# Adding a small early output store (`e0+1`) to the sync engine's DMA stream

A Trainium2 kernel in Tile, reviewed for correctness before it was run.

## The reference

~~~python
import numpy as np
def setup_inputs():
    batch, m, k, n = 16, 512, 1024, 768
    return {
        "x": np.random.randn(batch, m, k).astype(np.float32),
        "weight": np.random.randn(k, n).astype(np.float32),
        "scale": np.float32(0.1),
        "add_value": np.random.randn(batch, m, n).astype(np.float32),
    }
def reference(x: np.ndarray, weight: np.ndarray, scale: float,
              add_value: np.ndarray) -> np.ndarray:
    return (scale * np.matmul(x, weight) + add_value).astype(np.float32)
import numpy as _np_drawn
_drawn = setup_inputs
def setup_inputs():
    _np_drawn.random.seed(67363958)
    return _drawn()
~~~

## The kernel before

This version passed the check below.

~~~python
from contextlib import ExitStack
import concourse.bass as bass
import concourse.tile as tile
from concourse import mybir
from concourse._compat import with_exitstack
P = 128
BLOCKS = ((0, 24), (24, 24), (48, 16))
X_SLOTS = 16
A_SLOTS = 32
W_SLOT = 16
CUT = 512
MM_BUFS = 4
XT_TILES = 4
LANES = 8
VA_BUFS = 2
MOVE = 4
STREAM = """
    x0+4 w0+8 x4+8 a0+8 a8+8 x12+4 x16+8 a16+8 x24+8 a24+8 x32+8 o0+8 o8+8 a32+8 x40+8
    a40+8 x48+8 x56+4 o16+8 o24+8 a48+4 x60+4 a52+4 a56+8 o32+16 o48+4 o52+8 o60+4
"""
def transfers():
    for word in STREAM.split():
        s, n = word[1:].split("+")
        yield word[0], int(s), int(n)
@with_exitstack
def tile_matmul_scale_add_kernel(
    ctx: ExitStack,
    tc: tile.TileContext,
    x: bass.AP,
    weight: bass.AP,
    scale: float,
    add_value: bass.AP,
    out: bass.AP,
):
    nc = tc.nc
    bf16 = mybir.dt.bfloat16
    fp32 = mybir.dt.float32
    x_f = x.flatten_outer_dims()
    add_f = add_value.flatten_outer_dims()
    out_f = out.flatten_outer_dims()
    M, K = x_f.shape
    _, N = weight.shape
    T = M // P
    MOVES = T // MOVE
    KC = K // (2 * P)
    KJ = 2 * KC
    def blocks(flat):
        return [(s, g, flat[P * s:P * (s + g), :].rearrange("(p t) n -> p t n", t=g))
                for s, g in BLOCKS]
    x_v, add_v, out_v = blocks(x_f), blocks(add_f), blocks(out_f)
    w_v = weight.rearrange("(p r) n -> p r n", p=P)
    def rows(view, s, n):
        for first, g, block in view:
            if first <= s and s + n <= first + g:
                return block[:, s - first:s - first + n, :]
        raise ValueError((s, n))
    const = ctx.enter_context(tc.tile_pool(name="const", bufs=1))
    psum = ctx.enter_context(
        tc.tile_pool(name="psum", bufs=1, space=bass.MemoryType.PSUM))
    xs = const.tile([P, X_SLOTS, K], fp32, name="xs")
    ao = const.tile([P, A_SLOTS, N], fp32, name="ao")
    w_bf = const.tile([P, KJ, N], bf16, name="w_bf")
    RUN = K // 4
    va = [const.tile([P, MOVE, 4, RUN], bf16, name=f"va{i}") for i in range(VA_BUFS)]
    xt = const.tile([P, XT_TILES, KC, P], fp32, name="xt")
    mm = psum.tile([P, MM_BUFS, 1024], fp32, name="mm")
    stream = list(transfers())
    lanes = [tc.alloc_semaphore(f"lane{i}") for i in range(LANES)]
    landed = [(lanes[i % LANES], 16 * (i // LANES + 1)) for i in range(len(stream) - 1)]
    by_act, by_pool, pool_go, turned, casts, done, made = (
        tc.alloc_semaphore(name)
        for name in ("by_act", "by_pool", "pool_go", "turned", "casts", "done", "made"))
    TURNED = MOVE * VA_BUFS
    MADE = TURNED + MM_BUFS
    def carriers(op, s, n):
        return [mark for (o, a, k), mark in zip(stream, landed)
                if o == op and a < s + n and s < a + k]
    def slots(op, s, n):
        ring = X_SLOTS if op == "x" else A_SLOTS
        k = s % ring
        assert k + n <= ring
        return slice(k, k + n)
    def engine(eng):
        known = {}
        def need(sem, value):
            if known.get(id(sem), 0) < value:
                eng.wait_ge(sem, value)
                known[id(sem)] = value
        return need
    def transfer(eng, op, s, n):
        if op == "w":
            return eng.dma_start(ao[:, W_SLOT + s:W_SLOT + s + n, :], w_v[:, s:s + n, :])
        if op == "x":
            return eng.dma_start(xs[:, slots(op, s, n), :], rows(x_v, s, n))
        if op == "a":
            return eng.dma_start(ao[:, slots(op, s, n), :], rows(add_v, s, n))
        return eng.dma_start(rows(out_v, s, n), ao[:, slots(op, s, n), :])
    def sync_engine(eng):
        need = engine(eng)
        for (op, s, n), (sem, mark) in zip(stream, landed):
            last = s + n
            if mark > 16:
                need(sem, mark - 16)
            if op == "x" and last > X_SLOTS:
                moved = 8 * -(-(last - X_SLOTS) // MOVE)
                need(by_act, moved)
                need(by_pool, moved)
            if op == "a":
                if s < W_SLOT + KJ <= A_SLOTS and last > W_SLOT:
                    need(casts, KJ)
                if s >= A_SLOTS:
                    for old in carriers("o", s - A_SLOTS, n):
                        need(*old)
            if op == "o":
                need(made, MADE + last)
            transfer(eng, op, s, n).then_inc(sem, 16)
    def mover(eng, copy, parity, count, go=None):
        need = engine(eng)
        if go is None:
            eng.preload_act_table(mybir.ActivationFunctionType.Copy)
        for q in range(MOVES):
            for mark in carriers("x", MOVE * q, MOVE):
                need(*mark)
            if q >= VA_BUFS:
                need(turned, TURNED + MOVE * (q - VA_BUFS + 1))
            if go is not None:
                eng.sem_inc(go, 1)
            k = MOVE * q % X_SLOTS
            src = xs[:, k:k + MOVE, :].rearrange("p i (b k) -> p i b k", b=4)
            for a in (parity, parity + 2):
                for b in range(4):
                    copy(va[q % VA_BUFS][32 * b:32 * b + 32, :, a, :],
                         src[32 * a:32 * a + 32, :, b, :]).then_inc(count, 1)
    def vector_engine(eng):
        need = engine(eng)
        def cast_w(s, n):
            for mark in carriers("w", s, n):
                need(*mark)
            for h in range(s, s + n, 4):
                eng.tensor_copy(w_bf[:, h:h + 4, :], ao[:, W_SLOT + h:W_SLOT + h + 4, :]).then_inc(casts, 4)
        def turn(pair):
            move, half = divmod(pair, 2)
            need(by_act, 8 * (move + 1))
            need(by_pool, 8 * (move + 1))
            if pair > 1:
                need(done, 4 * (pair - 1))
            pairs = va[move % VA_BUFS][:, 2 * half:2 * half + 2, :, :].bitcast(fp32)
            eng.transpose(
                xt[:, 2 * half:2 * half + 2, :, :].rearrange("p i c (a m) -> p i c a m", a=4),
                pairs.rearrange("p i a (k c) -> p i c a k", c=KC),
            ).then_inc(turned, 2)
        def finish(pair):
            for mark in carriers("a", 2 * pair, 2):
                need(*mark)
            need(done, 4 * (pair + 1))
            a = ao[:, slots("a", 2 * pair, 2), :]
            q = 2 * (pair % 2)
            eng.scalar_tensor_tensor(
                a, mm[:, q:q + 2, 0:N], float(scale), a,
                op0=mybir.AluOpType.mult, op1=mybir.AluOpType.add).then_inc(made, 2)
        for op, s, n in stream:
            if op == "w":
                cast_w(s, n)
        turn(0)
        turn(1)
        for pair in range(T // 2):
            finish(pair)
            if pair + 2 < T // 2:
                turn(pair + 2)
    def matmul_again(eng, product, piece, weights, start, stop):
        return eng.add_instruction(mybir.InstMatmult(
            name=nc.get_next_instruction_name(),
            engine=eng.engine,
            ins=[eng.lower_ap(weights), eng.lower_ap(piece)],
            outs=[eng.lower_ap(product)],
            start_tensor_calc=start,
            stop_tensor_calc=stop,
            tile_size=(P, P),
            tile_position=(0, 0),
            ldweights=False,
        ))
    def tensor_engine(eng):
        eng.sem_inc(turned, TURNED)
        eng.sem_inc(made, MADE)
        eng.wait_ge(casts, KJ)
        with eng.Fori(TURNED + 2, TURNED + 2 + T, XT_TILES) as i:
            for q in range(XT_TILES):
                if q % 2 == 0:
                    eng.wait_ge(turned, i + q if q else i)
                    eng.wait_ge(made, i + q if q else i)
                for j in range(KJ):
                    x2 = xt[:, q, j // 2, :].bitcast(bf16).rearrange("p (m r) -> p r m", r=2)
                    piece = x2[:, j % 2, :]
                    flags = dict(start=(j == 0), stop=(j == KJ - 1))
                    eng.matmul(mm[:, q, 0:CUT], piece, w_bf[:, j, 0:CUT], **flags)
                    m = matmul_again(eng, mm[:, q, CUT:N], piece, w_bf[:, j, CUT:N], **flags)
                if q % 2:
                    m.then_inc(done, 4)
    with tc.tile_critical(no_gpsimd_drain=True):
        sync_engine(nc.sync)
        mover(nc.scalar, nc.scalar.copy, 0, by_act)
        mover(nc.gpsimd, nc.gpsimd.tensor_copy, 1, by_pool, pool_go)
        vector_engine(nc.vector)
        tensor_engine(nc.tensor)
    transfer(nc.sync, *stream[-1])
_INS = ['x', 'weight', 'scale', 'add_value']
_OUTS = [((16, 512, 768), 'float32')]
_NUMBERS = {'scale': 0.10000000149011612}
def kernel(**inputs):
    import numpy as _np
    import concourse.bacc as _bacc
    import concourse.tile as _tile
    from concourse import mybir as _mybir
    from concourse.bass_utils import run_bass_kernel_spmd as _run
    nc = _bacc.Bacc("TRN2", target_bir_lowering=False, num_devices=1)
    arrays, args = {}, []
    for name in _INS:
        if name in _NUMBERS:
            args.append(_NUMBERS[name])
            continue
        a = _np.ascontiguousarray(inputs[name])
        if a.dtype.kind in "iu":
            a = a.astype(_np.int64)
        arrays[f"in_{name}_dram"] = a
        args.append(nc.dram_tensor(f"in_{name}_dram", a.shape, _mybir.dt.from_np(a.dtype), kind="ExternalInput").ap())
    for i, (shape, dtype) in enumerate(_OUTS):
        dt = _mybir.dt.from_np(_np.dtype(dtype))
        args.append(nc.dram_tensor(f"out_{i}_dram", shape, dt, kind="ExternalOutput").ap())
    with _tile.TileContext(nc) as tc:
        tile_matmul_scale_add_kernel(tc, *args)
    r = _run(nc, [arrays], core_ids=[0])
    got = tuple(r.results[0][f"out_{i}_dram"] for i in range(len(_OUTS)))
    return got[0]
~~~

## The change

The change sends a 16 by 16 corner of output tile 0 to DRAM as soon as the first pair of tiles is finished, ahead of the bulk stores. A new stream letter `e` selects that corner from both `out` and `ao`, and it waits on `made` as an ordinary store does. The later `o0+8` still writes the whole of tiles 0 to 7, so the result is meant to be unchanged while the output path is exercised early and the following loads are paced behind the first result.

~~~diff
--- before.py
+++ after.py
@@ -11,13 +11,14 @@
 CUT = 512
 MM_BUFS = 4
 XT_TILES = 4
 LANES = 8
+EARLY = 16
 VA_BUFS = 2
 MOVE = 4
 STREAM = """
-    x0+4 w0+8 x4+8 a0+8 a8+8 x12+4 x16+8 a16+8 x24+8 a24+8 x32+8 o0+8 o8+8 a32+8 x40+8
-    a40+8 x48+8 x56+4 o16+8 o24+8 a48+4 x60+4 a52+4 a56+8 o32+16 o48+4 o52+8 o60+4
+    x0+4 w0+8 x4+8 a0+8 a8+8 x12+4 x16+8 a16+8 e0+1 x24+8 a24+8 x32+8 o0+8 o8+8 a32+8
+    x40+8 a40+8 x48+8 x56+4 o16+8 o24+8 a48+4 x60+4 a52+4 a56+8 o32+16 o48+4 o52+8 o60+4
 """
 def transfers():
     for word in STREAM.split():
         s, n = word[1:].split("+")
@@ -93,8 +94,11 @@
         if op == "x":
             return eng.dma_start(xs[:, slots(op, s, n), :], rows(x_v, s, n))
         if op == "a":
             return eng.dma_start(ao[:, slots(op, s, n), :], rows(add_v, s, n))
+        if op == "e":
+            return eng.dma_start(rows(out_v, s, n)[0:EARLY, :, 0:EARLY],
+                                 ao[0:EARLY, slots(op, s, n), 0:EARLY])
         return eng.dma_start(rows(out_v, s, n), ao[:, slots(op, s, n), :])
     def sync_engine(eng):
         need = engine(eng)
         for (op, s, n), (sem, mark) in zip(stream, landed):
@@ -110,9 +114,9 @@
                     need(casts, KJ)
                 if s >= A_SLOTS:
                     for old in carriers("o", s - A_SLOTS, n):
                         need(*old)
-            if op == "o":
+            if op in "oe":
                 need(made, MADE + last)
             transfer(eng, op, s, n).then_inc(sem, 16)
     def mover(eng, copy, parity, count, go=None):
         need = engine(eng)
~~~

## The check

The check is the build for the chip, then a run in the instruction-level simulator with its race detector on. The run must end, and the outputs must be finite and agree with the reference within bounds. The ways it can end:

A. it passes
B. a data race: two accesses to the same memory (SBUF, PSUM or DRAM) that nothing orders
C. a semaphore race: a wait that different increments can meet, or an increment or clear that is not ordered with a wait and can change what the wait sees
D. deadlock or hang: instructions wait on each other for ever, whether the build finds the cycle, the simulator stops, or the run times out
E. NaN or inf turns up in an output or on the way
F. wrong values: finite, but they differ from the reference by more than the check allows
G. a read of memory that was never written or still holds another tile's data, or an access out of bounds
H. the build refuses the kernel: no space, an operand or instruction that the hardware rules do not allow, or a check of the builder such as low-precision accumulation
I. the chip stops the program with an error

## The review, before the run

**Stream positions.** With `e0+1` inserted, the order is 0 `x0`, 1 `w0`, 2 `x4`, 3 `a0`, 4 `a8`, 5 `x12`, 6 `x16`, 7 `a16`, 8 `e0`, 9 `x24`, 10 `a24`, 11 `x32`, 12 `o0`, 13 `o8`, 14 `a32`, 15 `x40`, 16 `a40`. Lanes are `i % 8`. So `e0` uses lane 0 with mark 32, `o0` lane 4 with mark 32, and `a32` lane 6 with mark 32.

**DRAM, `e0` against `o0` (least trust).** `e0` writes `rows(out_v, 0, 1)[0:EARLY, :, 0:EARLY]`. `o0+8` writes all of tiles 0 to 7, which includes those 16 by 16 elements. A wait on lane 0 reaching 32 before `o0` is issued would order them.
- The sync engine's waits from index 8 to 12 come from `need(sem, mark - 16)`, which gives lanes 0, 1, 2, 3 and 4 at 16. The rest are `by_act`, `by_pool` and `made`.
- Lane 0 at 32 is first awaited at index 16 (`a40`), after `o0` has been issued.
- The vector engine and the movers wait only on carriers of `w`, `a` and `x`. Before `o0` that means lane 0 at 16 (`x0`), never 32.

No chain of waits therefore leads from the completion of `e0` to `o0`. Both are issued on the sync queue, but the Trainium skill's "DMA: Bandwidth & Descriptors" page says that two DMAs through one engine are not ordered and that only the completion semaphore orders them. The bytes are equal and `e0` would normally land long before, so values would survive. A detector that works by ordering still sees two unordered writes.

**SBUF, `e0` read against `a32` write.** `a32+8` refills `ao` slots 0 to 7, and `e0` reads slot 0. The guard is `for old in carriers("o", s - A_SLOTS, n)`, which matches only letter `o`. It waits for `o0` on lane 4 at 32, not for `e0` on lane 0 at 32. The completion of `o0` does not carry the completion of `e0` through a semaphore. This is a second unordered pair, and it also precedes index 16.

The old stream offers no cover. Each reuse there goes through a semaphore: `casts` for `w` to `a16`, `by_act`/`by_pool` for `x`, and `carriers("o", ...)` for `a`. Eight lanes with a wait per lane also suggest that queue order was never relied on.

**`e0` read against its producer: safe.** `finish(0)` raises `made` by 2 over the tensor engine's 12. The wait is `MADE + last` = 13, which is met only at 14, after the tile is written.

**Deadlock: closed.** `e0` holds the queue until `finish(0)`. That needs `x0`, `w0` and `a0` (indices 0, 1, 3), `turn(0)` and `turn(1)` from move 0, and `done` at 4 after q = 1. All of these loads are issued before index 8. `x24` then needs 32 copies counted on each mover. Move 3 needs `turn(3)`, which follows `finish(1)` and depends on nothing later in the stream.

**Lane counts: safe.** Indices 0 to 27 have marks, and index 28 (`o60`) stays outside the critical section. Each reuse of a lane waits for the previous mark, so no two transfers in flight share a semaphore.

**Semaphore races: safe.** `made` is raised by the tensor engine's initial 12 and by the vector engine in order. Reaching 13 needs both for the first pair.

**Shapes and bounds: safe.** Both sides of `e0` are [16, 1, 16] fp32 with a contiguous last dimension. `slots("e", 0, 1)` falls to the `A_SLOTS` ring and gives slot 0. `rows` finds block 0.

**Numerics and uninitialised reads: unchanged.** The matmul, transpose and scale-add code is not touched, and `e0` reads finished data.

The remaining chance of a pass is that the detector treats transfers on one queue as ordered, or judges only by overlap in time.

A 0.21, B 0.73, C 0.02, D 0.01, E 0.005, F 0.005, G 0.005, H 0.01, I 0.005.

Forecast: B.

## The result

The version failed with a data race.

~~~text
RaceCondition: Single-core race (core 0)
WRITE(out_0_dram) without proper synchronization with prior op WRITE(out_0_dram) that updates lane0 to 32, but this WRITE only waited on lane0 >= 16. Both are SDMA packets (numbered per (queue, engine) ring, over the whole run, in the order their producers registered them): prior is packets on HWDGE queue of SP (qSPDynamicHW) engines 0,1,2,3,4,5,6,7,8,9,10,11,12,13,14,15 (#8 on engine 0); current is packets on HWDGE queue of SP (qSPDynamicHW) engines 0,1,2,3,4,5,6,7,8,9,10,11,12,13,14,15 (#12 on engine 0): the two DMAs spray these bytes over their engines differently (or the simulator does not
Prior Instruction I-83 :  SP DMACopy wait:S[made]>=13 out=[dt.float32@out_0_dram_set:[[18432, 16], [1, 16]]] in=[dt.float32@ao_62_set:[[24576, 16], [1, 16]]] queue=qSPDynamicHW mode=Copy oob_is_err=True cce_op=AluOpType.bypass single_packet=False ant_dge_precooked=True  update:S[lane0]+=16
Current Instruction I-96 :  SP DMACopy wait:S[made]>=20 out=[dt.float32@out_0_dram_set:[[18432, 128], [1, 6144]]] in=[dt.float32@ao_62_set:[[24576, 128], [1, 6144]]] queue=qSPDynamicHW mode=Copy oob_is_err=True cce_op=AluOpType.bypass single_packet=False ant_dge_precooked=True  update:S[lane4]+=16
Prior Instruction Traceback:
Current Instruction Traceback:
~~~

## The repair

A later version passed the same check. Against the failing version:

~~~diff
--- before.py
+++ after.py
@@ -115,6 +115,9 @@
                 if s >= A_SLOTS:
                     for old in carriers("o", s - A_SLOTS, n):
                         need(*old)
+            if op == "o":
+                for early in carriers("e", s, n):
+                    need(*early)
             if op in "oe":
                 need(made, MADE + last)
             transfer(eng, op, s, n).then_inc(sem, 16)
~~~

## Why

**The two writes.** The new stream word `e0+1` writes a corner of output tile 0 with `rows(out_v, s, n)[0:EARLY, :, 0:EARLY]`. The word `o0+8` later writes tiles 0 to 7 whole, including those 16 by 16 elements. Before the change each output element had a single store, so no store needed to wait for another.

**The count.** `e0` is at index 8 of the stream and `o0` at index 12. With `lanes[i % LANES]` and eight lanes, `e0` gets lane 0 with mark 32, and `o0` gets lane 4 with mark 32.

Before issuing `e0`, the sync engine runs `need(sem, mark - 16)`, which is lane 0 at 16, the completion of `x0`. Indices 9 to 12 do the same for lanes 1 to 4. The loads at 9 and 11 also wait on `by_act` and `by_pool`, and `o0` waits on `made`. Lane 0 at 32 is first awaited at index 16, `a40`, which is issued after `o0`. Hence the report: the prior write "updates lane0 to 32, but this WRITE only waited on lane0 >= 16".

The printed instructions match. I-83 waits for `made` at 13, which is `MADE` = 12 plus `last` = 1, and I-96 waits for 20, which is 12 + 8. The packet numbers #8 and #12 equal the stream positions.

**Why the shared queue does not help.** Both transfers run on all 16 engines of the SP queue. `e0` has 16 rows, so each engine gets one. `o0` has 128 rows, eight per engine. By the swizzle on the Trainium skill's page "DMA: Bandwidth & Descriptors", which that page shows for a transfer into 128 partitions, rows 0 to 15 of `o0` would belong to engines 0 to 3. At least 12 of the 16 shared rows would then go through different engines. This fits the tool's words that the two DMAs "spray these bytes over their engines differently".

**The repair.** These lines add the missing wait:

`for early in carriers("e", s, n):`
`need(*early)`

For `o0+8` the overlap test in `carriers` matches `e0`, and the sync engine waits for lane 0 at 32 before issuing `o0`. Only `e0` can lift lane 0 from 16 to 32, and the 16 was already awaited before `e0` was issued. The wait therefore means that `e0` has landed in full. This is a real ordering and not a silenced check. The version with it passed.

The same wait also covers the refill of `ao` slot 0. `a32` comes after `o0` in the sync engine's program, so it too is issued after `e0` has finished reading. The guard `carriers("o", s - A_SLOTS, n)` is unchanged.

The line `if op in "oe":` orders `e0` after its producer. It was right already and has no part in the fault.

**Not settled.** The tool stopped at the DRAM pair, so no run shows whether it would also have reported the read by `e0` against the write by `a32`. The printed message is cut off inside its parenthesis, where it begins an alternative to the different spray ("or the simulator does not"). Whether the detector accepts two transfers that split their rows the same way as ordered was not run.

## On a chip

Wrong values look unlikely from the overlap itself: nothing in the code changes `ao` slot 0 between the issue of `e0` and the completion of `o0`, so either order of the two writes leaves the same bytes in the corner, provided that `e0` has read the slot before `a32` refills it. The order is not guaranteed on a chip either, because the DMA page of the Trainium skill says that only a completion semaphore orders two DMAs. That page also says that transfers under 512 bytes are done as read-modify-write, without giving the range, so whether the 64-byte rows of `e0` could put back stale neighbouring bytes is not settled.

## The review in hindsight

The review was right in letter and in place. The deciding step was to number the stream and look for the first wait that covers `e0`: "Lane 0 at 32 is first awaited at index 16 (`a40`), after `o0` has been issued." The tool's message states the same gap of 16 against 32.

It left the effect of the shared queue as its main remaining doubt. Dividing 16 rows and 128 rows over 16 engines, with the page's swizzle for the 128, would have pointed to most shared rows using different engines.

The same omission weakens its second pair, `e0` against `a32`. The review calls it unordered because "The completion of `o0` does not carry the completion of `e0` through a semaphore." The page it named describes the increment as a strongly ordered write, landing after every earlier write of that engine. Both stores use all 16 engines, so on a chip, by that description, the full count of `o0` would imply that `e0` had landed. No run shows how the detector judges that pair.

## What to carry to other kernels

When a store is added to bytes that another store also writes, look for a wait on the first store's full completion count before the second is issued; equal data and a shared queue do not replace it. With semaphores dealt out in rotation, number the transfers and find the first wait that reaches the new transfer's mark. A guard that selects transfers by kind, such as `carriers("o", ...)`, does not see a new kind, so each guard over the touched buffers needs to be read again.
